# A change to a kernel

A Trainium2 kernel in raw Bass. Each change is traced through the code before it is run; then its result is given, and at the end why.

## The inputs

From the reference program:

~~~python
D_MODEL = 1024
BATCH = 1
SEQ = 256
DEPTH = 2
HEAD_DIM = 64
A_HEADS = 8
A_KV_HEADS = 2
A_WIDTH = A_HEADS * HEAD_DIM
A_KV_WIDTH = A_KV_HEADS * HEAD_DIM
IDX_HEADS = 4
IDX_DIM = 64
IDX_SCALE = (IDX_HEADS * IDX_DIM) ** -0.5
TOPK_MAX = 256
POOL_WINDOWS = (2, 4, 8, 16)
POOL_GROUP = 128
POOL_WIDTH = POOL_GROUP * len(POOL_WINDOWS)
EVEN_MIX_WIDTH = A_WIDTH + POOL_WIDTH
EVEN_IN_COLS = A_WIDTH + 2 * A_KV_WIDTH + IDX_HEADS * IDX_DIM + IDX_DIM + IDX_HEADS + POOL_WIDTH
C_HEADS = 16
C_WIDTH = C_HEADS * HEAD_DIM
D_FF = -(-8 * D_MODEL // (3 * 256)) * 256
N_EVEN = (DEPTH + 1) // 2
N_ODD = DEPTH // 2
Q_BLOCK = 128
EPS = 1e-6
DEPTH_2 = 1
RET_HEADS = 4
RET_DK = 128
RET_DV = 256
RET_CHUNK = 128
ROPE_BASE = 10000.0
MOBA_HEADS = 8
MOBA_DH = 64
MOBA_BLOCK = 256
MOBA_TOPK = 3
MOBA_QBLOCK = 64
FFN_HIDDEN = ((8 * D_MODEL + 3 * 256 - 1) // (3 * 256)) * 256
RET_QK = RET_HEADS * RET_DK
RET_V = RET_HEADS * RET_DV
MOBA_W = MOBA_HEADS * MOBA_DH
RMS_EPS = 1e-6
def setup_inputs(seed=0):
    out = dict(first_inputs(seed))
    for name, value in second_inputs(seed + 1).items():
        if name != "x":
            out[name + "_2"] = value
    return out
def setup_inputs(seed=0):
    import zlib
    import numpy as np
    out = dict(_drawn_inputs(seed))
    spreads = {}
    factors = {'ev_q_norm_g': 5.926,
     'ev_k_norm_g': 5.84,
     'norm1_w_2': 6.104,
     'q_norm_w_2': 8.0,
     'k_norm_w_2': 8.0,
     'norm2_w_2': 5.477}
    for name, (base, spread) in spreads.items():
        noise = np.random.default_rng([zlib.crc32(name.encode()), seed]).standard_normal(out[name].shape)
        drawn = base * np.exp(spread * noise) if base else spread * noise
        out[name] = __import__('jax').numpy.asarray(drawn.astype(out[name].dtype))
    for name, factor in factors.items():
        out[name] = (out[name] * factor).astype(out[name].dtype)
    return out
~~~

## The kernel

This version passes the check below. Parts that the changes do not touch are left out, as marked.

~~~python
from contextlib import ExitStack
import concourse.bass as bass
from concourse import mybir
import numpy as np
F32 = mybir.dt.float32
F32R = mybir.dt.float32r
ALU = mybir.AluOpType
ACT = mybir.ActivationFunctionType
AX_X = mybir.AxisListType.X
P = 128
SEQ = 256
NT = SEQ // P
D = 1024
KD = D // P
HD = 64
FF = 2816
FC = 256
# ... lines 18 to 24 left out
RET_HEADS = 4
# ... lines 26 to 30 left out
UNIT = 2048
RING = 3
SETS = SET_A, SET_B, SET_C = (0, 1), (2, 3), (4, 5)
TALL_MID = (2, 3, 4, 5)
TALL_ENDS, TALL_SPLIT = (6, 7, 0, 1), (0, 1, 4, 5)
XT_BANKS = ((6, 7), (2, 3))
# ... lines 37 to 55 stand in the diff
FFN_AT = {name: i for i, name in enumerate(FFN_ORDER)}
DOWNS = [name[1] for name in FFN_ORDER if name[0] == "D"]
DOWN_SEQ = {c: i for i, c in enumerate(DOWNS)}
CONST_COLS = {}
# ... lines 60 to 65 left out
def constants():
    c = np.zeros((P, CONST_N), np.float32)
    def put(name, a):
        at, n = CONST_COLS[name]
        c[:, at:at + n] = np.asarray(a, np.float32).reshape(P, n)
# ... lines 71 to 78 left out
    src, dst = t[:, None], t[None, :]
# ... lines 80 to 96 left out
def program(nc, x, norm_mix_g, norm_ffn_g, ev_w_in, ev_w_out, ev_q_norm_g, ev_k_norm_g, ev_pool_w,
# ... lines 98 to 103 left out
    def add_wide(w, c0, n=512):
        at = len(units)
        units.extend([wide_src(w, c0, n, 0), wide_src(w, c0, n, 4)])
        return at
    def add_tall(w, pairs):
        at = len(units)
# ... lines 110 to 112 left out
    def add_ffn():
        at = len(units)
# ... lines 115 to 123 left out
    U_FFN = [add_ffn()]
# ... lines 125 to 138 left out
    FFN_W = [(ffn_w1[0], ffn_w3[0], ffn_w2[0]), (ffn_w1[1], ffn_w3[1], ffn_w2[1]),
# ... lines 140 to 142 left out
    FFN_NORM = (1, 3, 6)
    with ExitStack() as ctx:
        def sb(name, shape, dt=F32):
            return ctx.enter_context(nc.sbuf_tensor(name, shape, dt))
        def sem(name):
            return ctx.enter_context(nc.semaphore(name))
# ... lines 149 to 152 left out
        xn = sb("xn", [P, NT, D])
        xh = sb("xh", [P, KD, SEQ], F32R)
        xl = sb("xl", [P, KD, SEQ], F32R)
        mh = sb("mh", [P, KD, SEQ], F32R)
        ml = sb("ml", [P, KD, SEQ], F32R)
# ... lines 158 to 168 left out
        def const(name):
            at, n = CONST_COLS[name]
# ... lines 171 to 200 left out
        class Carve:
            def __init__(self, at=0):
                self.at = at
            def __call__(self, n):
                self.at += n
                assert self.at <= 14 * 1024, self.at
                return arena[:, self.at - n:self.at]
        def blocks(ap, n):
            return ap.rearrange("p (t n) -> p t n", t=n)
        take = Carve()
        f_silu, f_hidden = blocks(take(NT * FC), NT), blocks(take(NT * FC), NT)
        X11, X12, X22, X21, XT1, XT2 = (take(UNIT) for _ in range(6))
# ... lines 213 to 220 stand in the diff
        SOFTMAX_END = take.at
        e_sq = blocks(take(NT * 512), NT)
        e_kk = blocks(take(NT * P), NT)
# ... lines 224 to 275 left out
        high_ready, low_ready, unit_used = sem("high_ready"), sem("low_ready"), sem("unit_used")
# ... lines 277 to 280 left out
        xn_ready, xT_ready, xh_ready, xl_ready = sem("xn_ready"), sem("xT_ready"), sem("xh_ready"), sem("xl_ready")
        x_added = sem("x_added")
        wide_ready = [sem("wide_ready_a"), sem("wide_ready_b"), sem("wide_ready_c")]
        tall_part = sem("tall_part")
        silu_ready, hidden_ready = sem("silu_ready"), sem("hidden_ready")
        hiddenT_ready, gh_ready, gl_ready = sem("hiddenT_ready"), sem("gh_ready"), sem("gl_ready")
# ... lines 287 to 292 stand in the diff
        c12_ready, c22_ready, c21_ready = sem("c12_ready"), sem("c22_ready"), sem("c21_ready")
        pair_silu, pair_hidden = sem("pair_silu"), sem("pair_hidden")
        headT_ready, headT_copied = sem("headT_ready"), sem("headT_copied")
# ... lines 296 to 319 left out
        def bank(b, c0=0, c1=512):
            return psum[:, b, c0:c1]
# ... lines 322 to 329 left out
        def nth(k, t, q):
            return 4 * k + (t + 2 * q if k == 0 else 2 * t + q) + 1
# ... lines 332 to 349 left out
        def chunk_done(eng, unit, t):
            if t:
                eng.wait_ge(unit_used, unit + 2)
            else:
                s = chunk_set(unit)
                before = sum(1 for u, ss, _ in wide_chunks if ss == s and u < unit)
                steps = (len(PLAIN) - 1) * sum(1 for u in U_FFN if u < unit) if s == 0 else 0
                eng.wait_ge(wide_ready[s], before + steps + 1)
        def step_done(eng, f, c, t):
            if t:
                eng.wait_ge(unit_used, U_FFN[f] + FFN_AT["U", c, 1] + 1)
            else:
                ss = step_set(c)
                before = sum(1 for u, s, _ in wide_chunks if s == ss and u < U_FFN[f])
                eng.wait_ge(wide_ready[ss], before + ((len(PLAIN) - 1) * f + PLAIN.index(c) if c else f + 1))
        def step_set(c):
            return 0 if c else 2
        def plain_seq(f, c):
# ... lines 368 to 375 stand in the diff
            if c in PLAIN:
                return f_hidden[:, 0, :], f_hidden[:, 1, :]
            return (f_half, f_C21[:, 0:FC]) if c in PAIRS else (f_C12[:, 0:FC], f_C22[:, 0:FC])
# ... lines 379 to 401 left out
        def _(sp):
            def ring_slot_free(n):
                m = RING_AT[n]
                if m >= RING:
                    sp.wait_ge(low_ready, RING_UNITS[m - RING] + 1)
                return m % RING
            def load(n):
                r = ring_slot_free(n)
                for k0, cols, src in units[n]:
                    rows = src.shape[0] // P
                    dst = raw[:, r, k0 * cols:(k0 + rows) * cols].rearrange("p (k c) -> p k c", k=rows)
                    done = first_half_in[HALVED.index(n)] if n in HALVED and k0 == 0 else landed[r]
                    sp.dma_start(dst, src.rearrange("(k p) c -> p k c", p=P)).then_inc(done, 16)
            def up_quarter(f, dst, c, second, done):
                dst = dst.rearrange("p (k c) -> p k c", k=4)
                for j in range(2):
                    src = FFN_W[f][j][second * 4 * P:(second + 1) * 4 * P, c * FC:(c + 1) * FC]
                    sp.dma_start(dst[:, :, j * FC:(j + 1) * FC], src.rearrange("(k p) c -> p k c", p=P)).then_inc(done, 16)
            def load_up(f, c, second):
                r = ring_slot_free(U_FFN[f] + FFN_AT["U", c, second])
                up_quarter(f, raw[:, r, :], c, second, landed[r])
            def load_down(f, c):
                r = ring_slot_free(U_FFN[f] + FFN_AT["D", c])
                for j in range(2):
                    sp.dma_start(raw[:, r, j * D:(j + 1) * D], FFN_W[f][2][c * FC + j * P:c * FC + (j + 1) * P, :]
# ... lines 427 to 444 stand in the diff
                    load_up(f, p + 2, 0)
                    after_low("P", p, 5)
                    up_quarter(f, X11, p + 3, 0, x11_in)
                    load_up(f, p + 2, 1)
# ... lines 449 to 466 stand in the diff
                             ).then_inc(x_in[t][q], 16)
            def load_consts(first, last, done):
                c0, c1 = CONST_COLS[first][0], sum(CONST_COLS[last])
# ... lines 470 to 493 left out
        def _(pool):
# ... lines 495 to 501 left out
            def row_rstd(k, e):
                for t in range(NT):
                    i = 2 * k + t
                    pool.wait_ge(sumsq_ready, 2 * e + t + 1)
                    nc.gpsimd.tensor_scalar(msq[:, i:i + 1], sumsq[:, i:i + 1], 1.0 / D, EPS,
                                            ALU.mult, ALU.add).then_inc(msq_ready, 1)
# ... lines 508 to 523 left out
            def split_low(n):
                pool.wait_ge(high_ready, n + 1)
                pool.wait_ge(low_ready, n)
                nc.gpsimd.tensor_tensor(low[:, n % RING, :], raw[:, n % RING, :], high[:, n % RING, :].bitcast(F32), ALU.subtract
                                        ).then_inc(low_ready, 1)
# ... lines 529 to 547 left out
            for t in range(NT):
                pool.wait_ge(gn_var_ready, t + 1)
                nc.gpsimd.tensor_scalar(gn_var[:, t, :], gn_mv[:, t, :, 1], 1.0, GN_EPS,
                                        ALU.mult, ALU.add).then_inc(gn_step, 1)
# ... lines 552 to 556 left out
        def _(act):
# ... lines 558 to 569 left out
            def split_high_halves(n):
# ... lines 571 to 576 left out
                nc.scalar.activation(high[:, r, UNIT // 2:], raw[:, r, UNIT // 2:], ACT.Copy).then_inc(high_ready, 1)
            def x_high(k, e, dst=xh, amid={}):
                for t in range(NT):
                    for q in range(2):
                        if (t, q) in amid:
                            split_high(amid[t, q])
                        act.wait_ge(xT_ready, nth(k, t, q))
# ... lines 584 to 608 left out
            def headT_copy(event, dst, src, gain):
                act.wait_ge(headT_ready, event)
                nc.scalar.activation(dst, src, ACT.Copy, scale=gain).then_inc(headT_copied, 1)
# ... lines 612 to 632 left out
            def softmax_out(a, j):
                act.wait_ge(pv_ready, 4 * a + j + 1)
                nc.scalar.activation(blocks(mh[:, j, :], NT), pv_out(a, j, slice(None)), ACT.Copy).then_inc(pv_high, 1)
# ... lines 636 to 641 left out
            def ffn(f):
                n0 = U_FFN[f]
                r0, r1 = x_rstd(FFN_NORM[f], 0), x_rstd(FFN_NORM[f], 1)
                def gated(c, t):
                    step_done(act, f, c, t)
                    if plain_seq(f, c):
                        act.wait_ge(hidden_ready, 2 * plain_seq(f, c) - 1 + t)
                    nc.scalar.activation(f_silu[:, t, :], bank(SETS[step_set(c)][t], 0, FC), ACT.Silu,
                                         scale=x_rstd(FFN_NORM[f], t)).then_inc(silu_ready, 1)
                def hiddenT(c):
                    s = DOWN_SEQ[c]
                    act.wait_ge(hiddenT_ready, down_seq(f, c) + 1)
                    if s >= 2:
                        act.wait_ge(unit_used, n0 + FFN_AT["D", DOWNS[s - 2]] + 1)
                    nc.scalar.activation(gh[:, s % 2], bank(6).rearrange("p (k n) -> p k n", k=2), ACT.Copy).then_inc(gh_ready, 1)
                def up(c, second):
                    split_high(n0 + FFN_AT["U", c, second])
                def down(c):
                    split_high(n0 + FFN_AT["D", c])
                def pair_product_done(p, i):
                    act.wait_ge(unit_used, n0 + FFN_AT["P", p, i] + 1)
                def high_b11(p):
                    act.wait_ge(x11_in, 32 * pair_seq(f, p) + 32)
                    block_high(n0 + FFN_AT["P", p, 1], X11)
                def high_b21(p):
                    act.wait_ge(x21_in, 32 * pair_seq(f, p) + 32)
                    block_high(n0 + FFN_AT["P", p, 2], X21)
                def high_b22(p):
# ... lines 670 to 676 stand in the diff
                    pair_product_done(p, 2)
                    nc.scalar.activation(f_half, bank(0, 0, FC), ACT.Silu, scale=r0).then_inc(pair_silu, 1)
                def silu_of(p, c, ready):
                    act.wait_ge(ready, pair_seq(f, p) + 1)
# ... lines 681 to 700 stand in the diff
                def pair_end(p):
                    up(p + 2, 0)
                    silu_c11(p)
                    high_t(p, 7)
                    up(p + 2, 1)
                    silu_of(p, f_C12, c12_ready)
                    high_t(p, 4)
                    high_b11(p + 3)
                    gated(p + 2, 0)
                    silu_of(p, f_C22, c22_ready)
                    gated(p + 2, 1)
                    down(p + 1)
# ... lines 713 to 748 stand in the diff
            act.dma_start(ident, consts[:, 0:P]).then_inc(ident_in, 16)
            for t, q in FIRST_ORDER:
                if q:
                    split_high(t)
                act.wait_ge(xT_ready, nth(0, t, q))
                nc.scalar.activation(xh[:, 4 * q:4 * q + 4, t * P:(t + 1) * P],
                                     bank(XT_BANKS[t][q]).rearrange("p (k n) -> p k n", k=4), ACT.Copy).then_inc(xh_ready, 1)
            split_high_halves(U_KVQI)
            act.wait_ge(unit_used, U_KI + 2)
            nc.scalar.activation(e_kw, psum[0:KI_COLS, KW_BANK, 0:SEQ], ACT.Copy).then_inc(kw_copied, 1)
            split_high_halves(U_KVQI + 1)
            act.wait_ge(ident_in, 16)
            nc.scalar.activation(identr[:], ident, ACT.Copy).then_inc(masks_ready, 1)
# ... lines 762 to 775 left out
            for t in range(NT):
                nc.scalar.activation(e_vqi[:, t, :], bank(SET_A[t], P, 512), ACT.Copy, scale=x_rstd(0, t)).then_inc(vqi_copied, 1)
# ... lines 778 to 789 left out
            nc.scalar.activation(e_pm.rearrange("p (b j) n -> p b (j n)", b=2), psum[:, 4:6, :], ACT.Copy).then_inc(pooled_copied, 1)
# ... lines 791 to 836 left out
            def stick_aT(p):
# ... lines 838 to 840 left out
                nc.scalar.activation(o_aT[:, p % A_RING], psum[:, A_T_BANK:A_T_BANK + 2, 0:TRI], ACT.Copy).then_inc(aT_copied, 1)
# ... lines 842 to 875 left out
            U = U_P2[0]
# ... lines 877 to 936 left out
        def _(dve):
# ... lines 938 to 981 left out
            def residual(unit, end, banks):
                def add(t, h):
# ... lines 984 to 998 left out
            def head_sums(events, heads):
                for e in events:
                    dve.wait_ge(head_sq, e + 1)
                    sq = (e_sq if e < 4 else m_sq)[:, e % 2, 0:heads * HD]
                    nc.vector.tensor_reduce(head_ss[:, e, 0:heads], sq.rearrange("p (h d) -> p h d", h=heads),
                                            AX_X, ALU.add).then_inc(head_sum, 1)
                    dve.wait_ge(head_sum, e + 1)
                    nc.vector.tensor_scalar(head_ms[:, e, 0:heads], head_ss[:, e, 0:heads], 1.0 / HD, EPS,
                                            ALU.mult, ALU.add).then_inc(head_ms_ready, 1)
# ... lines 1008 to 1034 left out
            def softmax_out(a, j):
                dve.wait_ge(pv_high, 4 * a + j + 1)
                nc.vector.tensor_tensor(blocks(ml[:, j, :], NT), pv_out(a, j, slice(None)), blocks(mh[:, j, :].bitcast(F32), NT),
                                        ALU.subtract).then_inc(pv_low, 1)
# ... lines 1039 to 1044 left out
            def ffn(f):
                n0 = U_FFN[f]
                r0, r1 = x_rstd(FFN_NORM[f], 0), x_rstd(FFN_NORM[f], 1)
                def gated(c, t):
                    dve.wait_ge(silu_ready, 2 * plain_seq(f, c) + t + 1)
                    if c:
                        dve.wait_ge(hiddenT_ready, down_seq(f, PLAIN[PLAIN.index(c) - 1]) + 1)
                    nc.vector.scalar_tensor_tensor(out=f_hidden[:, t, :], in0=bank(SETS[step_set(c)][t], FC, 2 * FC),
                                                   scalar=x_rstd(FFN_NORM[f], t), in1=f_silu[:, t, :],
                                                   op0=ALU.mult, op1=ALU.mult).then_inc(hidden_ready, 1)
                def hiddenT(c):
                    b = DOWN_SEQ[c] % 2
                    dve.wait_ge(gh_ready, down_seq(f, c) + 1)
                    nc.vector.tensor_tensor(gl[:, b], bank(6).rearrange("p (k n) -> p k n", k=2), gh[:, b].bitcast(F32),
                                            ALU.subtract).then_inc(gl_ready, 1)
                def up(c, second):
                    split_low(n0 + FFN_AT["U", c, second])
# ... lines 1062 to 1100 stand in the diff
                    nc.vector.tensor_tensor(f_C12, bank(7), f_s1, ALU.add).then_inc(u2_ready, 1)
                def c12(p):
                    pair_product_done(p, 3)
                    dve.wait_ge(u2_ready, pair_seq(f, p) + 1)
                    nc.vector.tensor_tensor(f_C12, bank(1), f_C12, ALU.add).then_inc(c12_ready, 1)
                def u3_and_c22(p):
                    pair_product_done(p, 7)
                    nc.vector.tensor_tensor(f_C21, bank(7), f_s1, ALU.add).then_inc(u3_ready, 1)
                    dve.wait_ge(u3_ready, pair_seq(f, p) + 1)
                    dve.wait_ge(s5_ready, pair_seq(f, p) + 1)
                    nc.vector.tensor_tensor(f_C22, f_C21, f_C22, ALU.add).then_inc(c22_ready, 1)
                def c21(p):
                    pair_product_done(p, 4)
                    nc.vector.scalar_tensor_tensor(out=f_C21, in0=bank(7), scalar=r1, in1=f_C21, op0=ALU.mult, op1=ALU.add
                                                   ).then_inc(c21_ready, 1)
                def gate_c11(p):
                    dve.wait_ge(pair_silu, 4 * pair_seq(f, p) + 1)
                    nc.vector.scalar_tensor_tensor(out=f_half, in0=bank(0, FC, 2 * FC), scalar=r0, in1=f_half,
                                                   op0=ALU.mult, op1=ALU.mult).then_inc(pair_hidden, 1)
                def gate_of(p, c, nth_silu):
                    dve.wait_ge(pair_silu, 4 * pair_seq(f, p) + nth_silu)
# ... lines 1122 to 1149 stand in the diff
                    gate_of(p, f_C12, 2)
                    t1(p + 3)
                    low_of(p, 4)
                    u3_and_c22(p)
                    low_of(p + 3, 1)
                    gate_of(p, f_C22, 3)
                    gated(p + 2, 0)
# ... lines 1157 to 1209 stand in the diff
            first_gained = gained(0, 0)
            for t, q in FIRST_ORDER:
                first_gained(t, q)
# ... lines 1213 to 1282 left out
            dve.wait_ge(low_ready, U_EOUT + 1)
# ... lines 1284 to 1299 left out
            add = ffn(0)
# ... lines 1301 to 1338 left out
            add = ffn(1)
# ... lines 1340 to 1343 left out
            U = U_P2[0]
            for j in range(2 * len(U_P2)):
# ... lines 1346 to 1352 left out
                if last and c in (3, 4):
# ... lines 1354 to 1356 left out
                    for t in range(NT):
                        chunk_done(dve, unit, t)
                        src = bank(SETS[s][t]).rearrange("p (h x d) -> p h x d", h=RET_HEADS, x=2)
# ... lines 1360 to 1437 left out
            add = ffn(2)
# ... lines 1439 to 1442 left out
        def _(pe):
# ... lines 1444 to 1450 left out
            def wide_unit(n, second, banks, cols, done, xk=None, mid=None, free=(), bank_free=None):
                halved = n in HALVED
                if halved:
                    pe.wait_ge(first_half_low, HALVED.index(n) + 1)
                else:
                    pe.wait_ge(low_ready, n + 1)
                for t in range(NT):
                    for q, v in free:
                        pe.wait_ge(q, v - 1 + t)
                    if bank_free is not None:
                        pe.wait_ge(*bank_free[t])
                    if xk is not None:
                        wait_x(xk, t, second)
                    for k in range(4):
                        kk = 4 * second + k
                        if halved and t == 0 and k == 2:
                            pe.wait_ge(low_ready, n + 1)
                        s = (slice(None), kk, slice(t * P, (t + 1) * P))
                        ins = three_products(bank(banks[t], 0, cols), n, k, cols, xh[s], xl[s], 0, cols,
                                             kk == 0, kk == KD - 1)
                    if second and t == 0:
                        ins.then_inc(done, 1)
                    if mid and t == 0:
                        mid()
                ins.then_inc(unit_used, 1)
# ... lines 1476 to 1484 left out
            def tall_unit(n, sh, sl, k0, banks, start, stop, mid=None, xk=None, late=None):
                pe.wait_ge(low_ready, n + 1)
                order = [(k, h) for h in range(2) for k in range(2)] if stop else [(k, h) for k in range(2) for h in range(2)]
# ... lines 1488 to 1505 left out
            def xT(k, parts):
                for t, q in parts:
                    pe.wait_ge(xn_ready, nth(k, t, q))
# ... lines 1509 to 1536 left out
            def ffn(f, xk, late=None):
                n0 = U_FFN[f]
                def hiddenT(c):
                    if c in PLAIN:
                        pe.wait_ge(hidden_ready, 2 * plain_seq(f, c) + 2)
                    elif c in PAIRS:
                        pe.wait_ge(pair_hidden, 4 * pair_seq(f, c) + 4)
                    else:
                        pe.wait_ge(pair_hidden, 4 * pair_seq(f, c - 1) + 3)
                    if down_seq(f, c):
                        pe.wait_ge(gl_ready, down_seq(f, c))
                    rows = hidden_of(c)
                    transposes(6, [rows[t][:, k * P:(k + 1) * P] for k in range(2) for t in range(NT)], hiddenT_ready)
                def down(c, mid=None, late=None):
                    s = DOWN_SEQ[c]
                    pe.wait_ge(gl_ready, down_seq(f, c) + 1)
                    tall_unit(n0 + FFN_AT["D", c], gh[:, s % 2], gl[:, s % 2], 0, TALL_MID, s == 0, s == FSTEPS - 1, mid, late=late)
                def product(p, i, out, tile, start, stop):
                    n = n0 + FFN_AT["P", p, i]
                    pe.wait_ge(low_ready, n + 1)
# ... lines 1557 to 1559 left out
                def x_tile(t, q):
                    def tile(k):
                        s = (slice(None), 4 * q + k, slice(t * P, (t + 1) * P))
# ... lines 1563 to 1574 stand in the diff
                    ins.then_inc(rbc_ready, 1)
                def up_after_pair(p):
                    g = pair_seq(f, p)
                    wide_unit(n0 + FFN_AT["U", p + 2, 0], 0, SET_A, 512, wide_ready[0],
                              bank_free=((pair_hidden, 4 * g + 1), (c12_ready, g + 1)))
                def pair_begin(p):
                    g = pair_seq(f, p)
                    w = downs_within(p)
                    pe.wait_ge(hidden_ready, 2 * plain_seq(f, p - 1) + 1)
                    product(p, 1, bank(0), x_tile(0, 0), True, False)
                    down(w[0])
                    hiddenT(w[1])
# ... lines 1587 to 1597 stand in the diff
                    pe.wait_ge(s5_ready, g + 1)
                    product(p, 3, bank(1), sum_tile(4), False, True)
                def product_7(p):
                    pe.wait_ge(u2_ready, pair_seq(f, p) + 1)
                    product(p, 7, bank(7), sum_tile(3), False, True)
                def product_4(p):
                    pe.wait_ge(u3_ready, pair_seq(f, p) + 1)
                    product(p, 4, bank(7), x_tile(1, 1), True, True)
                def pair_end(p):
                    up_after_pair(p)
                    product_7(p)
                    wide_unit(n0 + FFN_AT["U", p + 2, 1], 1, SET_A, 512, wide_ready[0])
                    product_4(p)
# ... lines 1611 to 1624 stand in the diff
                x_row_scales()
# ... lines 1626 to 1636 stand in the diff
            for q in range(2):
                nc.tensor.matmul(bank(FIRST_GAIN_BANKS[q]), ones, gains[:, q * 512:(q + 1) * 512], start=True, stop=True
                                 ).then_inc(first_gain_ready, 1)
            pe.wait_ge(ident_in, 16)
            xT(0, FIRST_ORDER)
            def index_unit(second):
                n = U_KI + second
                pe.wait_ge(low_ready, n + 1)
                wait_x(0, 1, second)
                dst = psum[0:KI_COLS, KW_BANK, 0:SEQ]
                for k in range(4):
                    kk = 4 * second + k
                    wh, wl = slot_tile(high, n, k, KI_COLS), slot_tile(low, n, k, KI_COLS)
                    nc.tensor.matmul(dst, wh, xh[:, kk, :], start=kk == 0, stop=False, skip_group_check=True)
                    nc.tensor.matmul(dst, wl, xh[:, kk, :], start=False, stop=False, skip_group_check=True)
# ... lines 1652 to 1726 left out
            pe.wait_ge(low_ready, E0 + 1)
# ... lines 1728 to 1817 left out
            for u in range(16):
# ... lines 1819 to 1824 left out
                def mid():
# ... lines 1826 to 1849 left out
            for j in range(2 * len(U_P2)):
                c, second = divmod(j, 2)
                def mid():
# ... lines 1853 to 1895 left out
            for p in range(2):
                tall_unit(U_MOBA + p, mh, ml, 2 * p, TALL_ENDS, p == 0, p == 1,
                          mid=(lambda: pe.wait_ge(gates_ready, 8)) if p == 0 else None)
# ... lines 1899 to 1929 left out
~~~

## The check

Each version is built for the chip and then run in the instruction-level simulator with its race detector on. The run must end, and the outputs must be finite and agree with the reference within bounds. A version can fail by a data race, a semaphore race, a deadlock, NaN or inf, wrong values, a read of memory that it has not written, or a refusal by the build. The simulator fills memory that was never written with NaN and refuses most reads of bytes that still belong to an earlier tile. The race detector takes semaphore waits and drains, with what follows from them, as order. Queue order serves between TensorE's matmuls and transposes, except in the row-tile case below; on another engine it does not order a compute instruction's write after an earlier compute instruction's read, whatever the distance. It also counts as data races, when nothing orders them, two engines on one PSUM bank and 32-partition quadrant, reads included; two matmuls from different row tiles of one tiling mode into one bank and quadrant; and two Pool instructions in which different Q7 cores both read or both write the same 16 partitions, the cores being counted from each operand's start partition. A wait on an engine's compute instruction covers its earlier compute instructions. Most reads of SBUF or PSUM bytes last written under another tensor's name are refused, padding included.

## Change 1, to the kernel above

~~~diff
--- before.py
+++ after.py
@@ -37,19 +37,20 @@
 E_LB, M_LB = (0, 1), ((4, 5), (6, 7))
 KW_BANK, KW_T_BANK = 4, 5
 PT_BANK = 6
-PAIRS = (2, 5, 8)
-PLAIN = (0, 1, 4, 7, 10)
+PAIRS = FIRST_PAIR, MIDDLE_PAIR, LAST_PAIR = (3, 6, 9)
+PLAIN = (0, 1, 2, 5, 8)
 def downs_within(p):
-    return (0, 1) if p == PAIRS[0] else (p - 2, p - 1, p - 3)
+    return (1, 2) if p == FIRST_PAIR else (p - 2, p - 1, p - 3)
 def ffn_order():
-    order = [("U", 0, 0), ("U", 0, 1), ("U", 1, 0), ("U", 1, 1)]
+    order = [("U", 0, 0), ("U", 0, 1), ("U", 1, 0), ("U", 1, 1), ("D", 0), ("U", 2, 0), ("U", 2, 1)]
     for p in PAIRS:
         w = [("D", c) for c in downs_within(p)]
-        order += [("P", p, 1), w[0], ("P", p, 5), w[1], ("P", p, 6)] + w[2:] + [("P", p, 2), ("P", p, 3)]
-        if p < PAIRS[-1]:
+        order += [("P", p, 1), w[0], ("P", p, 5), w[1], ("P", p, 6)] + [d for d in w[2:] if p == MIDDLE_PAIR]
+        order += [("P", p, 2), ("P", p, 3)]
+        if p < LAST_PAIR:
             order += [("U", p + 2, 0), ("P", p, 7), ("U", p + 2, 1), ("P", p, 4)]
         else:
-            order += [("P", p, 7), ("U", p + 2, 0), ("P", p, 4), ("D", p + 1), ("U", p + 2, 1), ("D", p), ("D", p + 2)]
+            order += [("P", p, 7), w[2], ("P", p, 4), ("D", p + 1), ("D", p)]
     return order
 FFN_ORDER = ffn_order()
 FFN_UNITS = len(FFN_ORDER)
@@ -213,8 +214,7 @@
         f_s1 = take(512)
         f_diag = blocks(take(NT * P), NT)
         f_ones = take(P)
-        f_x = XT1.rearrange("p (k n) -> p k n", k=KD)
-        f_sums = XT2.rearrange("p (s k n) -> p s k n", s=4, k=4)
+        f_x = XT2.rearrange("p (k n) -> p k n", k=KD)
         f_C12, f_C22, f_C21, f_half = xn[:, 0, 0:512], xn[:, 0, 512:1024], xn[:, 1, 0:512], xn[:, 1, 512:512 + FC]
         take = Carve()
         probs, probsT = blocks(take(2 * TRI), 2), blocks(take(2 * TRI), 2)
@@ -287,6 +287,7 @@
         head_sq, head_sum, head_ms_ready = sem("head_sq"), sem("head_sum"), sem("head_ms_ready")
         head_rs_ready, head_normed = sem("head_rs_ready"), sem("head_normed")
         x11_in, x12_in, x22_in, x21_in = sem("x11_in"), sem("x12_in"), sem("x22_in"), sem("x21_in")
+        x_copied = sem("x_copied")
         t_ready, prep_step, rbc_ready = sem("t_ready"), sem("prep_step"), sem("rbc_ready")
         sums_high, sums_low = sem("sums_high"), sem("sums_low")
         s1_ready, s5_ready, u2_ready, u3_ready = sem("s1_ready"), sem("s5_ready"), sem("u2_ready"), sem("u3_ready")
@@ -368,8 +369,6 @@
             return len(PLAIN) * f + PLAIN.index(c)
         def down_seq(f, c):
             return FSTEPS * f + DOWN_SEQ[c]
-        def t3_block(p):
-            return X12 if p == PAIRS[-1] else X22
         def pair_seq(f, p):
             return len(PAIRS) * f + PAIRS.index(p)
         def hidden_of(c):
@@ -427,18 +426,21 @@
                                  ).then_inc(landed[r], 16)
             def load_ffn(f):
                 n0 = U_FFN[f]
-                p = PAIRS[0]
+                p = FIRST_PAIR
                 load_up(f, 0, 0)
                 load_up(f, 0, 1)
                 load_up(f, 1, 0)
                 load_up(f, 1, 1)
                 sp.wait_ge(low_ready, ARENA_FREE[f])
+                load_down(f, 0)
                 up_quarter(f, X11, p, 0, x11_in)
                 up_quarter(f, X12, p + 1, 0, x12_in)
-                load_down(f, 0)
+                load_up(f, 2, 0)
                 up_quarter(f, X22, p + 1, 1, x22_in)
                 up_quarter(f, X21, p, 1, x21_in)
+                load_up(f, 2, 1)
                 load_down(f, 1)
+                load_down(f, 2)
                 for p in PAIRS[:-1]:
                     def after_low(*unit):
                         sp.wait_ge(low_ready, n0 + FFN_AT[unit] + 1)
@@ -449,18 +451,13 @@
                     load_down(f, p + 1)
                     after_low("P", p, 2)
                     up_quarter(f, X21, p + 3, 1, x21_in)
-                    after_low("U", p + 2, 0)
                     up_quarter(f, X12, p + 4, 0, x12_in)
                     load_down(f, p + 2)
-                    after_low("P", p, 7)
+                    after_low("P", p, 3)
                     up_quarter(f, X22, p + 4, 1, x22_in)
                     load_down(f, p)
-                p = PAIRS[-1]
-                load_up(f, p + 2, 0)
-                load_down(f, p + 1)
-                load_up(f, p + 2, 1)
-                load_down(f, p)
-                load_down(f, p + 2)
+                load_down(f, LAST_PAIR + 1)
+                load_down(f, LAST_PAIR)
             ARENA_FREE = (U_EOUT + 5, U_FFN[1] + 1, U_WO + 3)
             for t, q in FIRST_ORDER:
                 sp.dma_start(xs[:, t, q * 512:(q + 1) * 512], x[0, t * P:(t + 1) * P, q * 512:(q + 1) * 512]
@@ -670,7 +667,7 @@
                     act.wait_ge(x22_in, 32 * pair_seq(f, p) + 32)
                     block_high(n0 + FFN_AT["P", p, 3], X22)
                 def high_t(p, i):
-                    src, made = {5: (XT1, 1), 6: (XT2, 2), 4: (XT2, 3), 7: (t3_block(p), 4)}[i]
+                    src, made = {5: (XT1, 1), 6: (XT2, 2), 4: (XT2, 3), 7: (XT1, 4)}[i]
                     act.wait_ge(t_ready, 4 * pair_seq(f, p) + made)
                     block_high(n0 + FFN_AT["P", p, i], src)
                 def silu_c11(p):
@@ -681,20 +678,21 @@
                     nc.scalar.activation(c[:, 0:FC], c[:, 0:FC], ACT.Silu).then_inc(pair_silu, 1)
                 def pair_begin(p):
                     w = downs_within(p)
-                    if p > PAIRS[0]:
+                    if p > FIRST_PAIR:
                         hiddenT(w[0])
                     high_t(p, 5)
                     pair_product_done(p, 1)
                     nc.scalar.activation(f_s1, bank(0), ACT.Copy, scale=r0).then_inc(s1_ready, 1)
                     down(w[1])
-                    if p > PAIRS[0]:
+                    if p > FIRST_PAIR:
                         silu_of(p - 3, f_C21, c21_ready)
                     hiddenT(w[1])
                     high_t(p, 6)
                     pair_product_done(p, 5)
                     nc.scalar.activation(f_C22, bank(1), ACT.Copy).then_inc(s5_ready, 1)
-                    if p > PAIRS[0]:
+                    if p == MIDDLE_PAIR:
                         down(w[2])
+                    if p > FIRST_PAIR:
                         hiddenT(w[2])
                     high_b21(p)
                     high_b22(p)
@@ -713,36 +711,43 @@
                 def last_pair_end(p):
                     high_t(p, 7)
                     silu_c11(p)
-                    up(p + 2, 0)
+                    down(p - 3)
+                    silu_of(p, f_C12, c12_ready)
                     high_t(p, 4)
-                    silu_of(p, f_C12, c12_ready)
                     silu_of(p, f_C22, c22_ready)
                     down(p + 1)
                     hiddenT(p + 1)
-                    up(p + 2, 1)
                     silu_of(p, f_C21, c21_ready)
                     down(p)
                     hiddenT(p)
-                    gated(p + 2, 0)
-                    down(p + 2)
-                    gated(p + 2, 1)
-                    hiddenT(p + 2)
+                for t in range(NT):
+                    for q in range(2):
+                        act.wait_ge(xl_ready, nth(FFN_NORM[f], t, q))
+                        nc.scalar.activation(f_x[:, 4 * q:4 * q + 4, t * P:(t + 1) * P],
+                                             bank(XT_BANKS[t][q]).rearrange("p (k n) -> p k n", k=4), ACT.Copy).then_inc(x_copied, 1)
                 up(1, 1)
                 act.wait_ge(rstd_ready, 2 * NORMS.index(FFN_NORM[f]) + 2)
                 gated(0, 0)
                 gated(0, 1)
-                high_b11(PAIRS[0])
+                down(0)
                 hiddenT(0)
-                act.wait_ge(prep_step, 9 * f + 9)
-                nc.scalar.activation(mh[:].rearrange("p k n -> p (k n)"), XT2, ACT.Copy).then_inc(sums_high, 1)
-                down(0)
+                up(2, 0)
                 gated(1, 0)
                 gated(1, 1)
-                for p in PAIRS[:-1]:
-                    pair_begin(p)
-                    pair_end(p)
-                pair_begin(PAIRS[-1])
-                last_pair_end(PAIRS[-1])
+                act.wait_ge(prep_step, 8 * f + 8)
+                nc.scalar.activation(mh[:], f_x, ACT.Copy).then_inc(sums_high, 1)
+                up(2, 1)
+                high_b11(FIRST_PAIR)
+                hiddenT(1)
+                down(1)
+                gated(2, 0)
+                gated(2, 1)
+                pair_begin(FIRST_PAIR)
+                pair_end(FIRST_PAIR)
+                pair_begin(MIDDLE_PAIR)
+                pair_end(MIDDLE_PAIR)
+                pair_begin(LAST_PAIR)
+                last_pair_end(LAST_PAIR)
                 split_high(n0 + FFN_UNITS)
                 split_high(n0 + FFN_UNITS + 1)
             act.dma_start(gains[P - 1:P, :], NORM_G[0].rearrange("(o n) -> o n", o=1)).then_inc(first_gain_in, 16)
@@ -1062,39 +1067,48 @@
                 def down(c):
                     split_low(n0 + FFN_AT["D", c])
                 def low_of(p, i):
-                    src = {1: X11, 2: X21, 3: X22, 4: XT2, 5: XT1, 6: XT2, 7: t3_block(p)}[i]
+                    src = {1: X11, 2: X21, 3: X22, 4: XT2, 5: XT1, 6: XT2, 7: XT1}[i]
                     block_low(n0 + FFN_AT["P", p, i], src)
                 def pair_product_done(p, i):
                     dve.wait_ge(unit_used, n0 + FFN_AT["P", p, i] + 1)
+                def low_done(p, i):
+                    dve.wait_ge(low_ready, n0 + FFN_AT["P", p, i] + 1)
                 def t1(p):
                     dve.wait_ge(x11_in, 32 * pair_seq(f, p) + 32)
                     dve.wait_ge(x12_in, 32 * pair_seq(f, p) + 32)
+                    if p > FIRST_PAIR:
+                        low_done(p - 3, 7)
                     nc.vector.tensor_tensor(XT1, X12, X11, ALU.subtract).then_inc(t_ready, 1)
                 def t2(p):
                     dve.wait_ge(x22_in, 32 * pair_seq(f, p) + 32)
                     dve.wait_ge(t_ready, 4 * pair_seq(f, p) + 1)
+                    if p > FIRST_PAIR:
+                        low_done(p - 3, 4)
+                    else:
+                        dve.wait_ge(sums_low, f + 1)
                     nc.vector.tensor_tensor(XT2, X22, XT1, ALU.subtract).then_inc(t_ready, 1)
                 def t4(p):
                     dve.wait_ge(x21_in, 32 * pair_seq(f, p) + 32)
-                    dve.wait_ge(t_ready, 4 * pair_seq(f, p) + 2)
+                    low_done(p, 6)
                     nc.vector.tensor_tensor(XT2, X21, XT2, ALU.subtract).then_inc(t_ready, 1)
                 def t3(p):
-                    nc.vector.tensor_tensor(t3_block(p), X22, X12, ALU.subtract).then_inc(t_ready, 1)
+                    dve.wait_ge(t_ready, 4 * pair_seq(f, p) + 2)
+                    low_done(p, 5)
+                    nc.vector.tensor_tensor(XT1, X22, X12, ALU.subtract).then_inc(t_ready, 1)
                 def x_sums():
-                    at = 9 * f
+                    at = 8 * f
                     dve.wait_ge(rbc_ready, f + 1)
-                    dve.wait_ge(prep_step, at + 4)
+                    dve.wait_ge(x_copied, 4 * f + 4)
                     nc.vector.tensor_tensor(f_x, f_x, bank(7, 0, SEQ).unsqueeze(1).to_broadcast([P, KD, SEQ]), ALU.mult
                                             ).then_inc(prep_step, 1)
                     a11, a12, a21, a22 = (f_x[:, 4 * q:4 * q + 4, t * P:(t + 1) * P] for t in range(NT) for q in range(2))
-                    s1, s2, s3, s4 = (f_sums[:, i] for i in range(4))
+                    dve.wait_ge(prep_step, at + 4)
+                    nc.vector.tensor_tensor(a22, a21, a22, ALU.add).then_inc(prep_step, 1)
+                    nc.vector.tensor_tensor(a21, a11, a21, ALU.subtract).then_inc(prep_step, 1)
                     dve.wait_ge(prep_step, at + 5)
-                    nc.vector.tensor_tensor(s1, a21, a22, ALU.add).then_inc(prep_step, 1)
-                    nc.vector.tensor_tensor(s3, a11, a21, ALU.subtract).then_inc(prep_step, 1)
-                    dve.wait_ge(prep_step, at + 6)
-                    nc.vector.tensor_tensor(s2, s1, a11, ALU.subtract).then_inc(prep_step, 1)
-                    dve.wait_ge(prep_step, at + 8)
-                    nc.vector.tensor_tensor(s4, a12, s2, ALU.subtract).then_inc(prep_step, 1)
+                    nc.vector.tensor_tensor(a11, a22, a11, ALU.subtract).then_inc(prep_step, 1)
+                    dve.wait_ge(prep_step, at + 7)
+                    nc.vector.tensor_tensor(a12, a12, a11, ALU.subtract).then_inc(prep_step, 1)
                 def u2(p):
                     pair_product_done(p, 6)
                     dve.wait_ge(s1_ready, pair_seq(f, p) + 1)
@@ -1122,28 +1136,35 @@
                     nc.vector.tensor_tensor(c[:, 0:FC], c[:, FC:], c[:, 0:FC], ALU.mult).then_inc(pair_hidden, 1)
                 def pair_begin(p):
                     w = downs_within(p)
-                    if p > PAIRS[0]:
+                    if p > FIRST_PAIR:
                         hiddenT(w[0])
                     low_of(p, 5)
-                    if p > PAIRS[0]:
+                    if p > FIRST_PAIR:
                         c21(p - 3)
                     t2(p)
                     down(w[1])
                     hiddenT(w[1])
-                    if p > PAIRS[0]:
+                    if p > FIRST_PAIR:
                         gate_of(p - 3, f_C21, 4)
                     low_of(p, 6)
                     t4(p)
-                    if p > PAIRS[0]:
+                    if p == MIDDLE_PAIR:
                         down(w[2])
+                    if p > FIRST_PAIR:
                         hiddenT(w[2])
+                    t3(p)
+                    low_of(p, 2)
                 def pair_end(p):
-                    low_of(p, 2)
-                    u2(p)
-                    low_of(p, 3)
-                    t3(p)
-                    up(p + 2, 0)
-                    gate_c11(p)
+                    if p > FIRST_PAIR:
+                        u2(p)
+                        low_of(p, 3)
+                        up(p + 2, 0)
+                        gate_c11(p)
+                    else:
+                        low_of(p, 3)
+                        up(p + 2, 0)
+                        gate_c11(p)
+                        u2(p)
                     c12(p)
                     low_of(p, 7)
                     up(p + 2, 1)
@@ -1157,53 +1178,50 @@
                     gated(p + 2, 1)
                     down(p + 1)
                 def last_pair_end(p):
-                    t3(p)
-                    low_of(p, 2)
+                    low_of(p, 3)
                     u2(p)
-                    low_of(p, 3)
                     low_of(p, 7)
                     gate_c11(p)
-                    up(p + 2, 0)
+                    down(p - 3)
                     c12(p)
                     gate_of(p, f_C12, 2)
+                    low_of(p, 4)
                     u3_and_c22(p)
-                    low_of(p, 4)
                     gate_of(p, f_C22, 3)
                     down(p + 1)
                     hiddenT(p + 1)
-                    up(p + 2, 1)
                     c21(p)
                     gate_of(p, f_C21, 4)
+                    down(p)
                     hiddenT(p)
-                    down(p)
-                    gated(p + 2, 0)
-                    gated(p + 2, 1)
-                    down(p + 2)
-                    hiddenT(p + 2)
-                up(1, 1)
                 dve.wait_ge(rstd_ready, 2 * NORMS.index(FFN_NORM[f]) + 2)
                 nc.vector.memset(f_ones, 1.0).then_inc(prep_step, 1)
                 for t in range(NT):
                     nc.vector.tensor_scalar(f_diag[:, t, :], ident, x_rstd(FFN_NORM[f], t), None, ALU.mult).then_inc(prep_step, 1)
-                dve.wait_ge(xl_ready, nth(FFN_NORM[f], 1, 1))
-                nc.vector.tensor_tensor(f_x, xh[:].bitcast(F32), xl[:].bitcast(F32), ALU.add).then_inc(prep_step, 1)
+                t1(FIRST_PAIR)
+                up(1, 1)
                 gated(0, 0)
                 gated(0, 1)
-                low_of(PAIRS[0], 1)
+                x_sums()
                 hiddenT(0)
-                x_sums()
                 down(0)
-                dve.wait_ge(sums_high, f + 1)
-                nc.vector.tensor_tensor(ml[:].rearrange("p k n -> p (k n)"), XT2, mh[:].bitcast(F32).rearrange("p k n -> p (k n)"),
-                                        ALU.subtract).then_inc(sums_low, 1)
-                t1(PAIRS[0])
+                up(2, 0)
                 gated(1, 0)
                 gated(1, 1)
-                for p in PAIRS[:-1]:
-                    pair_begin(p)
-                    pair_end(p)
-                pair_begin(PAIRS[-1])
-                last_pair_end(PAIRS[-1])
+                dve.wait_ge(sums_high, f + 1)
+                nc.vector.tensor_tensor(ml[:], f_x, mh[:].bitcast(F32), ALU.subtract).then_inc(sums_low, 1)
+                up(2, 1)
+                low_of(FIRST_PAIR, 1)
+                hiddenT(1)
+                down(1)
+                gated(2, 0)
+                gated(2, 1)
+                pair_begin(FIRST_PAIR)
+                pair_end(FIRST_PAIR)
+                pair_begin(MIDDLE_PAIR)
+                pair_end(MIDDLE_PAIR)
+                pair_begin(LAST_PAIR)
+                last_pair_end(LAST_PAIR)
                 split_low(n0 + FFN_UNITS)
                 return residual(n0, n0 + FFN_UNITS, TALL_MID)
             nc.vector.memset(gains[0:P - 1, :], 0.0).then_inc(zeros_ready, 1)
@@ -1563,12 +1581,14 @@
                         return xh[s], xl[s]
                     return tile
                 def sum_tile(i):
+                    t, q = {1: (1, 1), 2: (0, 0), 3: (1, 0), 4: (0, 1)}[i]
                     def tile(k):
-                        s = (slice(None), 2 * (i - 1) + k // 2, slice(k % 2 * P, (k % 2 + 1) * P))
+                        s = (slice(None), 4 * q + k, slice(t * P, (t + 1) * P))
                         return mh[s], ml[s]
                     return tile
                 def x_row_scales():
-                    pe.wait_ge(prep_step, 9 * f + 3)
+                    pe.wait_ge(prep_step, 8 * f + 3)
+                    pe.wait_ge(x_copied, 4 * f + 4)
                     for t in range(NT):
                         ins = nc.tensor.matmul(bank(7, t * P, (t + 1) * P), f_ones, f_diag[:, t, :], start=True, stop=True,
                                                skip_group_check=True)
@@ -1587,11 +1607,11 @@
                     pe.wait_ge(sums_low, f + 1)
                     product(p, 5, bank(1), sum_tile(1), True, False)
                     down(w[1])
-                    if p > PAIRS[0]:
+                    if p > FIRST_PAIR:
                         hiddenT(w[2])
                         pe.wait_ge(c21_ready, g)
                     product(p, 6, bank(7), sum_tile(2), True, False)
-                    if p > PAIRS[0]:
+                    if p == MIDDLE_PAIR:
                         down(w[2])
                     pe.wait_ge(s1_ready, g + 1)
                     product(p, 2, bank(0), x_tile(0, 1), False, True)
@@ -1611,14 +1631,11 @@
                     hiddenT(p + 1)
                 def last_pair_end(p):
                     product_7(p)
-                    up_after_pair(p)
+                    down(p - 3)
                     hiddenT(p + 1)
                     product_4(p)
-                    down(p + 1)
-                    hiddenT(p)
-                    wide_unit(n0 + FFN_AT["U", p + 2, 1], 1, SET_A, 512, wide_ready[0])
-                    down(p, mid=lambda: hiddenT(p + 2))
-                    down(p + 2, late=late)
+                    down(p + 1, mid=lambda: hiddenT(p))
+                    down(p, late=late)
                 xT(xk, XT_BEFORE)
                 wide_unit(n0, 0, SET_C, 512, wide_ready[2], xk=xk, mid=lambda: xT(xk, XT_MID))
                 wide_unit(n0 + 1, 1, SET_C, 512, wide_ready[2], xk=xk)
@@ -1626,11 +1643,17 @@
                 wide_unit(n0 + 2, 0, SET_A, 512, wide_ready[0])
                 hiddenT(0)
                 wide_unit(n0 + 3, 1, SET_A, 512, wide_ready[0])
-                for p in PAIRS[:-1]:
-                    pair_begin(p)
-                    pair_end(p)
-                pair_begin(PAIRS[-1])
-                last_pair_end(PAIRS[-1])
+                down(0)
+                wide_unit(n0 + FFN_AT["U", 2, 0], 0, SET_A, 512, wide_ready[0],
+                          bank_free=[(hidden_ready, 2 * plain_seq(f, 1) + t + 1) for t in range(NT)])
+                hiddenT(1)
+                wide_unit(n0 + FFN_AT["U", 2, 1], 1, SET_A, 512, wide_ready[0])
+                pair_begin(FIRST_PAIR)
+                pair_end(FIRST_PAIR)
+                pair_begin(MIDDLE_PAIR)
+                pair_end(MIDDLE_PAIR)
+                pair_begin(LAST_PAIR)
+                last_pair_end(LAST_PAIR)
             pe.wait_ge(first_gain_in, 16)
             pe.wait_ge(ones_ready, 1)
             pe.wait_ge(zeros_ready, 1)
~~~

### Trace

**Step 1, the hunks in order.**
- `PAIRS` becomes (3, 6, 9) and `PLAIN` becomes (0, 1, 2, 5, 8); `ffn_order` changes.
- `f_x` moves to XT2, and `f_sums` goes.
- Semaphore `x_copied` is new.
- `t3_block` is removed, and T3 goes to XT1.
- SP load order: D0, D2 and U2 are placed early; X12 is refilled after low P2, X22 after low P3.
- ACT: `high_t`, pair begin and end, four copies from PSUM banks 6, 7, 2, 3 into `f_x`, and `mh` filled from `f_x`.
- DVE: `low_done` waits in t1 to t4, `x_sums` in place, 8 `prep_step` counts instead of 9, and reordered pair ends.
- PE: `sum_tile` remapped, `x_row_scales` waits, shorter last pair, U2 unit added.

**Step 2, unit order.** FFN_ORDER by hand: 0-3 U0, U1; 4 D0; 5, 6 U2; 7 P3,1; 8 D1; 9 P3,5; 10 D2; 11 P3,6; 12 P3,2; 13 P3,3; 14 U5,0; 15 P3,7; 16 U5,1; 17 P3,4; 18 P6,1; 19 D4; 20 P6,5; 21 D5; 22 P6,6; 23 D3; 24, 25 P6,2 and P6,3; 26-29; 30 P9,1; 31 D7; 32 P9,5; 33 D8; 34 P9,6; 35, 36 P9,2 and P9,3; 37 P9,7; 38 D6; 39 P9,4; 40 D10; 41 D9. That is 42 units, with every D column from 0 to 10 once.
ACT: `up(1,1)` 3, `down(0)` 4, `up(2,0)` 5, `up(2,1)` 6, b11 7, `down(1)` 8, t5 9, `down(2)` 10, t6 11, b21 12, b22 13, and so on; the last pair gives 37, 38, 39, 40, 41. DVE gives the same order. PE has `down(0)`, U2,0, `hiddenT(1)`, U2,1, then the pairs, also the same. The sequences agree.

**Step 3, can SP stall for ever?** Ring indices: D0 is 4, U2 5 and 6, D1 7, D2 8, U5 9 and 10, D4 11, D5 12, D3 13. D0 waits for the low of U0,1, then X11 and X12 load. `t1(FIRST_PAIR)` now stands before `up(1, 1)` on DVE and waits for those loads. `up(1,1)` is unit 3 and was the first low of `ffn`, so the lows of units 0 to 2 come earlier. D0 needs low 1 only, so no cycle forms. D2 waits for low 5, D5 for low 14, D3 for low 16, U8,0 for low 19, D10 for low 31 and D9 for low 33. Each comes before its consumer.

**Step 4, are XT1, XT2 and the X blocks overwritten too early?** t2 of pair 3 waits `sums_low`, whose producer waited `sums_high`, so both reads of `f_x` are over. t4 has `low_done(p, 6)`, which follows the ACT split through `high_ready`. t3 waits `t_ready` for t2's read of XT1 and `low_done(p, 5)`. The later t1 has `low_done(p - 3, 7)`, and the later t2 has `low_done(p - 3, 4)`. The `made` numbers 1, 2, 3, 4 fit the order t1, t2, t4, t3. X12 is refilled after low P2, and `t3(p)` stands before `low_of(p, 2)`. X22 is refilled after low P3, later than t2 and t3. These hold.

**Step 5, the PSUM copies.** ACT waits `xl_ready` at `nth(...)` before it reads XT_BANKS[t][q], so the subtraction has left that bank. PE reuses bank 7 in `x_row_scales`, behind `pe.wait_ge(x_copied, 4 * f + 4)`. Bank 6 (`hiddenT(0)`) and banks 2 and 3 (`down(0)`) come later on PE. No conflict appears. The lines that produce `xl` are left out.

**Step 6, counts.** `prep_step`: memset 1, diag 2 and 3, scaling 4, then 5, 6, 7, 8. ACT waits 8f+8 and PE 8f+3, both right. `wide_ready[0]` receives four increments per ffn (U1, U2, U5, U8) against `PLAIN.index(c)` 1 to 4. The U2 unit's `bank_free` waits hidden_ready 3 and 4 for f=0, which are the two `gated(1, t)`. `x_copied` reaches 4f+4.

**Step 7, values of the sums.** With a11=(t0,q0), a12=(t0,q1), a21=(t1,q0), a22=(t1,q1), in-place S1 lies in a22, S3 in a21, S2 in a11 and S4 in a12. `sum_tile` maps 1:(1,1), 2:(0,0), 3:(1,0), 4:(0,1). They match if the operations run strictly in order.

**Step 8, are the in-place operations ordered?** For f=0:
- op 5: `tensor_tensor(a22, a21, a22, ALU.add)` reads a21.
- op 6: `tensor_tensor(a21, a11, a21, ALU.subtract)` writes a21 and reads a11.
- `wait_ge(prep_step, at + 5)`
- op 7: `tensor_tensor(a11, a22, a11, ALU.subtract)` writes a11.

Before op 5 the wait is for value 4, the scaling. Between op 5 and op 6 there is no wait at all, and op 6 writes exactly the bytes that op 5 reads, `f_x[:, 0:4, 128:256]`. Both run on VectorE. By the check's rule, queue order on that engine does not order a write after an earlier read. The old code wrote the separate block s3 here, so it had no such pair.

**Step 9, does the next wait cover op 7?** It asks for 5, which op 5 supplies. Op 6, the reader of a11, brings 6. Op 7 writes a11 without having waited for that read, a second pair of the same kind. The wait for 7 before the write of a12 covers op 7 and everything earlier, so that one is sound. No semaphore of another engine stands among ops 5 to 7, so no transitive order helps. The Trainium skill's VectorE page says the drain is a start-to-start gap and not a visibility fence, so the drain closes neither pair.

**Step 10, remaining places.** `u2` after `gate_c11` in the first pair: PE's product 7 waits `u2_ready`. Before it PE runs U5,0 with `bank_free` on `pair_hidden` and `c12_ready`. c12 needs products 3 and 6, which are earlier on PE, and `low_of(p, 7)` follows c12. That gives no cycle. The last pair's gate, c12 and u3 order resolves likewise: `down(p - 3)` stands after `product_7` on PE, and low 38 after low 37.

**Step 11, weighing.** Deadlock, counts and values close on the printed lines. The unordered write over a21, and then the one over a11, occur in the first ffn on every schedule, and the detector is expected to report them. The forecast is a data race in `x_sums`.

Verdict before the run: it fails with a data race (chance of passing: 5 in 100).

### Result

The version passed the check.

## Why change 1 passed

A near version failed with a data race:

~~~text
RaceCondition: Single-core race (core 0)
WRITE(xn) without proper synchronization with prior op READ(xn) which is PE instruction #1105, but this WRITE is only synchronized with PE instructions through #1092.
Prior Instruction I-4882 :  PE Matmult wait:S[gl_ready]>=8 out=[dt.float32@psum_set+3072:[[4096, 128], [1, 128]]] in=[dt.float32@cst_set:[[3072, 128], [1, 128]], dt.float32@xn_set+1536:[[2048, 128], [1, 128]]] start_tensor_calc=True stop_tensor_calc=True is_transpose=True tile_size=(128, 128) tile_position=(0, 0) 
[cut]
~~~

From that version to this one:

~~~diff
--- before.py
+++ after.py
@@ -693,4 +693,5 @@
                     if p == MIDDLE_PAIR:
                         down(w[2])
+                    if p > FIRST_PAIR:
                         hiddenT(w[2])
                     high_b21(p)
@@ -712,5 +713,4 @@
                     silu_c11(p)
                     down(p - 3)
-                    hiddenT(p - 3)
                     silu_of(p, f_C12, c12_ready)
                     high_t(p, 4)
@@ -1151,4 +1151,5 @@
                     if p == MIDDLE_PAIR:
                         down(w[2])
+                    if p > FIRST_PAIR:
                         hiddenT(w[2])
                     t3(p)
@@ -1182,5 +1183,4 @@
                     low_of(p, 7)
                     gate_c11(p)
-                    hiddenT(p - 3)
                     down(p - 3)
                     c12(p)
@@ -1608,7 +1608,6 @@
                     product(p, 5, bank(1), sum_tile(1), True, False)
                     down(w[1])
-                    if p == MIDDLE_PAIR:
+                    if p > FIRST_PAIR:
                         hiddenT(w[2])
-                    if p > FIRST_PAIR:
                         pe.wait_ge(c21_ready, g)
                     product(p, 6, bank(7), sum_tile(2), True, False)
@@ -1632,5 +1631,4 @@
                     hiddenT(p + 1)
                 def last_pair_end(p):
-                    hiddenT(p - 3)
                     product_7(p)
                     down(p - 3)
~~~

The easiest break is the reuse of `f_half`. `hiddenT(6)` transposes pair 6's `f_half` on PE, and `silu_c11(9)` on ACT then overwrites it. The guard inside `silu_c11` is `pair_product_done(p, 2)`, which covers the transposes only if they precede product 2 on PE. Here `if p > FIRST_PAIR: hiddenT(w[2])` runs in `pair_begin(9)`, with `w[2]` = 6, before `product(p, 6, ...)` and `product(p, 2, ...)`. The wait on product 2 therefore covers them; the check states that a wait on an engine's compute instruction covers its earlier compute instructions. ACT's own `hiddenT(w[2])` in `pair_begin(9)` also waits on `hiddenT_ready` for these transposes before `silu_c11(9)`.

The near version issued `hiddenT(p - 3)` in `last_pair_end`, on PE after products 2 and 3 and on ACT after `silu_c11(p)`, so neither wait covered the transposes. Its message fits: the read is a transpose at `xn_set+1536`, which is `xn[:, 1, 512:...]`, the start of `f_half`. Its wait `gl_ready>=8` equals `down_seq(0, 6)`, because `DOWNS` is 0, 1, 2, 4, 5, 3, 7, 8, 6, 10, 9. The write was synchronized with PE only through #1092, while the read is #1105. The message does not print the writer, so `silu_c11(9)` is likely.

The in-place operations of `x_sums` were not reported, although the check's stated rule would order neither write after the earlier read. The printed material does not explain this. One untested possibility is that each writer also reads the bytes it overwrites.

On a chip. No chip run of this version is shown, and a pass in the simulator leaves that open.

The trace in hindsight. Steps 8 and 9 became the forecast. They describe the code correctly: no wait stands between `tensor_tensor(a22, a21, a22, ALU.add)` and `tensor_tensor(a21, a11, a21, ALU.subtract)`, and the wait for `at + 5` does not cover the next reader of a11. Both pairs are in the passing version, so the expectation in step 11 that the detector would report them was false. The stated rule supported that call, and the run disagrees with it. The Trainium skill's VectorE page warns about a same-engine read after a write, which is the other direction, so it did not strengthen the case.

No step visited `f_half`. Step 10 said that the last pair "resolves likewise" without asking when PE reads pair 6's half. Printed code gave the answer: `hiddenT(w[2])` precedes product 2, and `silu_c11` waits for product 2. The ring, unit and `prep_step` counts in steps 2, 3 and 6 recount correctly.

To carry over. When transposes move within a software pipeline, check that each one still precedes, on PE, the product whose completion lets another engine overwrite the buffer it reads.
